# A change to a kernel

A Trainium2 kernel in raw Bass for eight cores. Each change is traced through the code before it is run; then its result is given, and at the end why.

## The reference

~~~python
import jax, jax.numpy as jnp
from jax import lax
import numpy as np
D_MODEL = 2048
BATCH = 16
SEQ = 2048
DEPTH = 2
D_MIX = D_MODEL
GROUP_DIM = 128
N_GROUPS = D_MIX // GROUP_DIM
MLA_WIDTH = D_MIX // 2
V_HEAD_DIM = 128
MLA_HEADS = MLA_WIDTH // V_HEAD_DIM
QK_NOPE_DIM = 128
QK_ROPE_DIM = 64
Q_LORA_RANK = 512
KV_LORA_RANK = 512
ROPE_THETA = 10000.0
Q_BLOCK = 128
CONF_WIDTH = D_MIX // 4
CONF_KERNEL = 31
SC_WIDTH = D_MIX - MLA_WIDTH - CONF_WIDTH
SC_KERNEL = 3
D_FF = 256 * ((8 * D_MODEL // 3 + 255) // 256)
IN_WIDTH = Q_LORA_RANK + KV_LORA_RANK + QK_ROPE_DIM + 2 * CONF_WIDTH + 3 * SC_WIDTH
RMS_EPS = 1e-6
LN_EPS = 1e-5
kernel_name = "hymba_mla_conformer_shortconv_macaron"
def rms_norm(x, g):
    xf = x.astype(jnp.float32)
    y = xf * lax.rsqrt(jnp.mean(xf * xf, axis=-1, keepdims=True) + RMS_EPS)
    return (y * g.astype(jnp.float32)).astype(x.dtype)
def layer_norm(x, g, b):
    xf = x.astype(jnp.float32)
    mu = jnp.mean(xf, axis=-1, keepdims=True)
    d = xf - mu
    var = jnp.mean(d * d, axis=-1, keepdims=True)
    return (d * lax.rsqrt(var + LN_EPS) * g.astype(jnp.float32) + b.astype(jnp.float32)).astype(x.dtype)
def swiglu(x, w_gate, w_up, w_down):
    return (jax.nn.silu(x @ w_gate) * (x @ w_up)) @ w_down
def causal_depthwise_conv(x, w):
    k, c = w.shape
    return lax.conv_general_dilated(
        x, w[:, None, :], window_strides=(1,), padding=[(k - 1, 0)],
        dimension_numbers=("NWC", "WIO", "NWC"), feature_group_count=c)
def rope_tables(seq):
    inv = 1.0 / (ROPE_THETA ** (jnp.arange(0, QK_ROPE_DIM, 2, dtype=jnp.float32) / QK_ROPE_DIM))
    ang = jnp.arange(seq, dtype=jnp.float32)[:, None] * inv[None, :]
    return jnp.cos(ang), jnp.sin(ang)
def apply_rope(x, cos, sin):
    xf = x.astype(jnp.float32)
    half = xf.shape[-1] // 2
    x1, x2 = xf[..., :half], xf[..., half:]
    return jnp.concatenate([x1 * cos - x2 * sin, x2 * cos + x1 * sin], axis=-1).astype(x.dtype)
def mla(c_q, c_kv, k_rope, q_norm, w_uq, kv_norm, w_ukv, cos, sin):
    b, s, _ = c_q.shape
    q = (rms_norm(c_q, q_norm) @ w_uq).reshape(b, s, MLA_HEADS, QK_NOPE_DIM + QK_ROPE_DIM)
    q_nope = q[..., :QK_NOPE_DIM]
    q_rope = apply_rope(q[..., QK_NOPE_DIM:], cos[:, None, :], sin[:, None, :])
    k_rope = apply_rope(k_rope, cos, sin)
    kv = (rms_norm(c_kv, kv_norm) @ w_ukv).reshape(b, s, MLA_HEADS, QK_NOPE_DIM + V_HEAD_DIM)
    k_nope, v = kv[..., :QK_NOPE_DIM], kv[..., QK_NOPE_DIM:]
    scale = (QK_NOPE_DIM + QK_ROPE_DIM) ** -0.5
    outs = []
    for i in range(s // Q_BLOCK):
        q0, q1 = i * Q_BLOCK, (i + 1) * Q_BLOCK
        sc = (jnp.einsum("bqhd,bkhd->bhqk", q_nope[:, q0:q1], k_nope[:, :q1])
              + jnp.einsum("bqhr,bkr->bhqk", q_rope[:, q0:q1], k_rope[:, :q1]))
        sc = sc.astype(jnp.float32) * scale
        qpos = q0 + jnp.arange(Q_BLOCK)[:, None]
        kpos = jnp.arange(q1)[None, :]
        sc = jnp.where(kpos <= qpos, sc, -jnp.inf)
        p = jax.nn.softmax(sc, axis=-1).astype(v.dtype)
        outs.append(jnp.einsum("bhqk,bkhd->bqhd", p, v[:, :q1]))
    o = jnp.concatenate(outs, axis=1)
    return o.reshape(b, s, MLA_HEADS * V_HEAD_DIM)
def conformer_conv(a, g, dw_w, dw_b, ln_g, ln_b):
    u = a * jax.nn.sigmoid(g)
    u = causal_depthwise_conv(u, dw_w) + dw_b
    u = layer_norm(u, ln_g, ln_b)
    return jax.nn.silu(u)
def short_conv(b_gate, c_gate, xs, w):
    return b_gate * causal_depthwise_conv(c_gate * xs, w)
def setup_inputs(seed: int = 0) -> dict:
    key = jax.random.key(seed)
    ks = jax.random.split(key, 24)
    f32 = jnp.float32
    L = DEPTH
    def w(k, shape, fan_in):
        return jax.random.normal(k, shape, f32) * (fan_in ** -0.5)
    def gain(k, shape):
        return 1.0 + 0.02 * jax.random.normal(k, shape, f32)
    def small(k, shape):
        return 0.02 * jax.random.normal(k, shape, f32)
    return {
        "x": jax.random.normal(ks[0], (BATCH, SEQ, D_MODEL), f32),
        "ffn1_norm": gain(ks[1], (L, D_MODEL)),
        "ffn1_w_gate": w(ks[2], (L, D_MODEL, D_FF), D_MODEL),
        "ffn1_w_up": w(ks[3], (L, D_MODEL, D_FF), D_MODEL),
        "ffn1_w_down": w(ks[4], (L, D_FF, D_MODEL), D_FF),
        "mix_norm": gain(ks[5], (L, D_MODEL)),
        "w_in": w(ks[6], (L, D_MODEL, IN_WIDTH), D_MODEL),
        "q_norm": gain(ks[7], (L, Q_LORA_RANK)),
        "w_uq": w(ks[8], (L, Q_LORA_RANK, MLA_HEADS * (QK_NOPE_DIM + QK_ROPE_DIM)), Q_LORA_RANK),
        "kv_norm": gain(ks[9], (L, KV_LORA_RANK)),
        "w_ukv": w(ks[10], (L, KV_LORA_RANK, MLA_HEADS * (QK_NOPE_DIM + V_HEAD_DIM)), KV_LORA_RANK),
        "conf_dw_w": w(ks[11], (L, CONF_KERNEL, CONF_WIDTH), CONF_KERNEL),
        "conf_dw_b": small(ks[12], (L, CONF_WIDTH)),
        "conf_ln_g": gain(ks[13], (L, CONF_WIDTH)),
        "conf_ln_b": small(ks[14], (L, CONF_WIDTH)),
        "sc_w": w(ks[15], (L, SC_KERNEL, SC_WIDTH), SC_KERNEL),
        "mix_out_norm": gain(ks[16], (L, N_GROUPS, GROUP_DIM)),
        "w_o": w(ks[17], (L, D_MIX, D_MODEL), D_MIX),
        "ffn2_norm": gain(ks[18], (L, D_MODEL)),
        "ffn2_w_gate": w(ks[19], (L, D_MODEL, D_FF), D_MODEL),
        "ffn2_w_up": w(ks[20], (L, D_MODEL, D_FF), D_MODEL),
        "ffn2_w_down": w(ks[21], (L, D_FF, D_MODEL), D_FF),
        "final_norm": gain(ks[22], (D_MODEL,)),
    }
def reference(x, ffn1_norm, ffn1_w_gate, ffn1_w_up, ffn1_w_down, mix_norm, w_in,
              q_norm, w_uq, kv_norm, w_ukv, conf_dw_w, conf_dw_b, conf_ln_g, conf_ln_b,
              sc_w, mix_out_norm, w_o, ffn2_norm, ffn2_w_gate, ffn2_w_up, ffn2_w_down,
              final_norm):
    b, s, _ = x.shape
    cos, sin = rope_tables(s)
    widths = [Q_LORA_RANK, KV_LORA_RANK, QK_ROPE_DIM, CONF_WIDTH, CONF_WIDTH, SC_WIDTH, SC_WIDTH, SC_WIDTH]
    split_at = [int(v) for v in np.cumsum(widths)[:-1]]
    h = x
    for l in range(DEPTH):
        h = h + 0.5 * swiglu(rms_norm(h, ffn1_norm[l]), ffn1_w_gate[l], ffn1_w_up[l], ffn1_w_down[l])
        z = rms_norm(h, mix_norm[l]) @ w_in[l]
        c_q, c_kv, k_rope, conf_a, conf_g, sc_b, sc_c, sc_x = jnp.split(z, split_at, axis=-1)
        o_mla = mla(c_q, c_kv, k_rope, q_norm[l], w_uq[l], kv_norm[l], w_ukv[l], cos, sin)
        o_conf = conformer_conv(conf_a, conf_g, conf_dw_w[l], conf_dw_b[l], conf_ln_g[l], conf_ln_b[l])
        o_sc = short_conv(sc_b, sc_c, sc_x, sc_w[l])
        y = jnp.concatenate([o_mla, o_conf, o_sc], axis=-1).reshape(b, s, N_GROUPS, GROUP_DIM)
        y = rms_norm(y, mix_out_norm[l]).reshape(b, s, D_MIX)
        h = h + y @ w_o[l]
        h = h + 0.5 * swiglu(rms_norm(h, ffn2_norm[l]), ffn2_w_gate[l], ffn2_w_up[l], ffn2_w_down[l])
    return rms_norm(h, final_norm)
~~~

## The kernel

This version passes the check below. Parts that the changes do not touch are left out, as marked.

~~~python
import numpy as np
from contextlib import ExitStack
import concourse.bass as bass
import concourse.mybir as mybir
from concourse.bass_utils import run_bass_kernel_spmd
F32 = mybir.dt.float32
BF16 = mybir.dt.bfloat16
ALU = mybir.AluOpType
AF = mybir.ActivationFunctionType
D = 2048
KC = 16
DFF = 5632
FC = 44
NPART = 4
FPP = 11
T = 512
H = 8
NS = 6
NH = 5
NHO = 2
RMS_EPS = 1e-6
# ... lines 22 to 28 stand in the diff
    'win': (29, 2048), 'uq': (8, 1024), 'ukv': (8, 1024), 'wo': (16, 2048),
    'g2': (44, 2048), 'u2': (44, 2048), 'd2': (64, 1408),
}
CAST_N = 4
class Sched:
# ... lines 34 to 42 left out
        self.res = {}
# ... lines 44 to 58 left out
    def _wait(self, eng, stamp):
        sem, key, val, peng = stamp
        if peng == eng:
            if eng == 'pe':
                return
        if val <= 0 or self.seen[eng].get(key, 0) >= val:
            return
        self.h[eng].wait_ge(sem, val)
        self.nwait += 1
        self.seen[eng][key] = val
    def _deps(self, eng, reads, writes):
        need = {}
        def add(stamp):
            k = stamp[1]
            if k not in need or need[k][2] < stamp[2]:
                need[k] = stamp
# ... lines 75 to 85 left out
        for s in need.values():
            self._wait(eng, s)
# ... lines 88 to 96 left out
    def _stamp(self, eng):
        return (self.sem[eng], self.semkey[eng], self.cnt[eng], eng)
    def op(self, eng, name, kw, reads=(), writes=()):
# ... lines 100 to 105 left out
    def mm(self, groups, reads=(), writes=()):
        self._deps('pe', reads, writes)
        ins = None
        for out, pairs, start, stop in groups:
            n = len(pairs)
            for i, (l, r) in enumerate(pairs):
                ins = self.nc.tensor.matmul(out, l, r, start=(start and i == 0), stop=(stop and i == n - 1))
                self.ninst += 1
        self.cnt['pe'] += 1
        ins.then_inc(self.sem['pe'], 1)
        self._commit(self._stamp('pe'), 'pe', reads, writes)
    def dma(self, q, out, in_, reads=(), writes=(), semname='d', serialize=True, commit=True):
        ds = self.dsem.get(semname)
        if ds is None:
            ds = [self._newsem(semname), 0]
            self.dsem[semname] = ds
        if serialize and ds[1] > 0:
            self._wait(q, (ds[0], semname, ds[1], 'dma'))
# ... lines 124 to 128 left out
        stamp = (ds[0], semname, ds[1], 'dma')
        if commit:
            self._commit(stamp, 'dma:' + semname, reads, writes)
        return stamp
    def wait_all_dma(self, eng):
        for name, ds in self.dsem.items():
            if ds[1] > 0:
                self._wait(eng, (ds[0], name, ds[1], 'dma'))
class Step:
    __slots__ = ('loads', 'fn', 'w', 'rel')
    def __init__(self, fn, loads=(), w=0.0, rel=None):
        self.loads = list(loads)
# ... lines 141 to 146 stand in the diff
    out = []
    acc = 0.0
# ... lines 149 to 157 left out
def build(nL, nS, S):
    nc = bass.Bass("TRN2", target_bir_lowering=False, dynamic_dma_scratch_size=8192)
    NT = S // T
    NKB = S // 128
    NV = nS * NT
    NPAR = nL * NPL + 16
    xT = nc.dram_tensor("xT", [NV * KC * 128, T], F32, kind="ExternalInput").ap()
    outT = nc.dram_tensor("outT", [NV * KC * 128, T], F32, kind="ExternalOutput").ap()
    hd = {'x': xT, 'out': outT}
# ... lines 167 to 173 stand in the diff
    wsrc, wdst = {}, {}
    for k, (nsl, W) in KINDS.items():
        wsrc[k] = nc.dram_tensor("w_" + k, [nL * nsl * 128, W], F32, kind="ExternalInput").ap()
        wdst[k] = nc.dram_tensor("b_" + k, [nL * nsl * 128, W], BF16, kind="Internal").ap()
    par_d = nc.dram_tensor("par", [128, NPAR], F32, kind="ExternalInput").ap()
    cst_d = nc.dram_tensor("cst", [128, S], F32, kind="ExternalInput").ap()
    msk_d = nc.dram_tensor("msk", [128, 128], F32, kind="ExternalInput").ap()
    dmat_d = nc.dram_tensor("dmat", [128, 128], F32, kind="ExternalInput").ap()
    with ExitStack() as stack:
        def sb(name, shape, dt):
# ... lines 184 to 190 stand in the diff
        ones = sb("ones", [128, 128], BF16)
        mask = sb("mask", [128, 128], BF16)
        dmat = sb("dmat_sb", [128, 128], F32)
        hin = sb("hin", [128, NH, T], F32)
        hout = sb("hout", [128, NHO, T], F32)
        accM = sb("accM", [128, T], F32)
        accS = sb("accS", [128, T], F32)
        sqt = sb("sqt", [128, 2, T], F32)
        lnt = sb("lnt", [128, T], F32)
        rsM = sb("rsM", [128, T], F32)
# ... lines 201 to 207 stand in the diff
        ubuf = sb("ubuf", [128, 4, T + 32], F32)
        uh = sb("uh", [128, 4, 32], F32)
        cacc = sb("cacc", [128, 4, T], F32)
        mbuf = sb("mbuf", [128, T + 4], F32)
# ... lines 212 to 218 stand in the diff
        krT = sb("krT", [128, S], BF16)
# ... lines 220 to 225 stand in the diff
        c32 = kvb[:, 0:4 * T].rearrange("p (a b) -> p a b", b=T)
        KVW = 4 * HS
# ... lines 228 to 231 left out
        def vkeys(i, a, b):
            return ovl((2 * i + 1) * HS + a // 2, (2 * i + 1) * HS + b // 2)
# ... lines 234 to 239 stand in the diff
            v = rot.get(name, 0)
            rot[name] = v + 1
            return v % n
# ... lines 243 to 249 left out
        def act(out, in_, func, reads, writes, **kw):
            sch.op('act', 'activation', dict(out=out, in_=in_, func=func, **kw), reads, writes)
        def tt(out, in0, in1, op, reads, writes, eng='dve'):
            sch.op(eng, 'tensor_tensor', dict(out=out, in0=in0, in1=in1, op=op), reads, writes)
        def stt(out, in0, scalar, in1, op0, op1, reads, writes):
            sch.op('dve', 'scalar_tensor_tensor',
                   dict(out=out, in0=in0, scalar=scalar, in1=in1, op0=op0, op1=op1), reads, writes)
# ... lines 257 to 260 left out
            sch.op('dve', 'tensor_scalar', kw, reads, writes)
# ... lines 262 to 267 stand in the diff
            nsl, W = KINDS[kind]
            si = nxt('slot', NS)
            r0 = (l * nsl + idx) * 128
# ... lines 271 to 306 stand in the diff
        def rstd_from(ps_ap, pkey, out_ap, okey, scale, eps):
            act(lnt[:, :], ps_ap, AF.Ln, [pkey], ['lnt'], scale=scale, bias=eps)
            act(out_ap, lnt[:, :], AF.Exp, ['lnt'], [okey], scale=-0.5)
        def fin2(bank, rs, rkey, i):
            sch.mm([(ps[:, bank, :], [(ones[:, :], smb[:, i, :])], True, True)],
# ... lines 312 to 321 stand in the diff
        class FFN:
            def __init__(self, which, l, s, t):
# ... lines 324 to 329 left out
                else:
# ... lines 331 to 336 stand in the diff
                if self.src == 'x':
                    for kc in range(KC):
                        st.append(Step(lambda i, kc=kc: sumsq(hin[:, i, :], ('hin', i), accP, 'accP', kc == 0),
                                       [('h', 'x', v, kc)]))
# ... lines 341 to 352 stand in the diff
                            [('hin', i), rk, 'par'], [('xnM', kc)])
# ... lines 354 to 360 left out
                    def g(sl, f=f, box=box):
                        b = bankM()
                        box['g'] = b
                        sch.mm([(ps[:, b, :], [(slots[:, sl, kc * 128:(kc + 1) * 128], xnM[:, kc, :])
                                               for kc in range(KC)], True, True)],
                               reads=[('slot', sl)] + xkM, writes=[('ps', b)])
                        gi = f % 2
                        act(sgt[:, gi, :], ps[:, b, :], AF.Tanh, [('ps', b)], [('sg', gi)], scale=0.5)
                        stt(sgt[:, gi, :], sgt[:, gi, :], 1.0, ps[:, b, :], ALU.add, ALU.mult,
                            [('ps', b), ('sg', gi)], [('sg', gi)])
                    def u(sl, f=f, box=box):
                        b = bankM()
                        sch.mm([(ps[:, b, :], [(slots[:, sl, kc * 128:(kc + 1) * 128], xnM[:, kc, :])
                                               for kc in range(KC)], True, True)],
                               reads=[('slot', sl)] + xkM, writes=[('ps', b)])
                        gi = f % 2
                        tt(actb[:, f, :], ps[:, b, :], sgt[:, gi, :], ALU.mult,
                           [('ps', b), ('sg', gi)], [('act', f)])
# ... lines 379 to 381 left out
            def dn(self):
                st = []
                gk, uk, dk = self.k
                for dc in range(KC):
                    box = {}
                    for q in range(NPART):
                        def d(sl, *hi, dc=dc, q=q, box=box):
# ... lines 389 to 391 left out
                            sch.mm([(ps[:, b, :], [(slots[:, sl, i * 128:(i + 1) * 128], actb[:, q * FPP + i, :])
                                                   for i in range(FPP)], q == 0, q == NPART - 1)],
                                   reads=[('slot', sl)] + [('act', q * FPP + i) for i in range(FPP)],
# ... lines 395 to 400 stand in the diff
                                sumsq(hout[:, o, :], ('hout', o), accM, 'accM', dc == 0)
                                hstore(self.dst, self.v, dc, o)
                        ld = [('w', dk, self.l, q * 16 + dc)]
# ... lines 404 to 407 left out
            def post(self):
# ... lines 409 to 415 stand in the diff
                    for kc in range(KC):
                        def f(i, kc=kc):
                            o = nxt('hout', NHO)
                            stt(hout[:, o, :], hin[:, i, :], pc(fcol + kc), rsP[:, :], ALU.mult, ALU.mult,
                                [('hin', i), 'rsP', 'par'], [('hout', o)])
# ... lines 421 to 429 stand in the diff
            sch.mm([(ps[:, 3, :], [(ones[:, :], sqb[:, i, :])], True, True)],
# ... lines 431 to 434 left out
        def mix_steps(l, s, t):
# ... lines 436 to 444 left out
            def add(fn, loads=(), n=0, rel=None):
                if n:
                    def g(*a):
                        fn(*a)
                        bg(n)
                    st.append(Step(g, loads, 0.0, rel))
# ... lines 451 to 457 stand in the diff
                    sch.op('dve', 'memset', dict(ap=mh[:, :, :], constant=0.0), [], [('mh', j) for j in range(4)])
            add(a0)
            for k2 in range(KC // 2):
                def f(i0, i1, k2=k2):
                    for i, kc in ((i0, 2 * k2), (i1, 2 * k2 + 1)):
                        stt(xnS[:, kc, :], hin[:, i, :], pc(base + 16 + kc), rsS[:, :], ALU.mult, ALU.mult,
                            [('hin', i), 'rsS', 'par'], [('xnS', kc)])
# ... lines 465 to 497 left out
                    def f(sl, j=j):
                        b = win(sl)
                        act(c32[:, j, :], ps[:, b, :], AF.Copy, [('ps', b)], ckeys(j))
                        act(lnb[:, j, :], ps[:, b, :], AF.Square, [('ps', b)], [('lnb', j)])
# ... lines 502 to 527 left out
            for j in range(4):
# ... lines 529 to 546 left out
                def fb(sl, j=j, box=box):
                    b = win(sl)
                    a2, a2k = box['a2']
                    tt(c32[:, j, :], ps[:, b, :], a2, ALU.mult, [('ps', b), a2k], ckeys(j))
# ... lines 551 to 560 stand in the diff
                    i = box['i']
                    sch.mm([(ps[:, 3, :], [(ones[:, :], sqb[:, i, :])], True, True)],
                           reads=[('sqb', i), 'ones'], writes=[('ps', 3)])
# ... lines 564 to 571 stand in the diff
            def proj(h):
                i = h % 2
                r0 = (par2 * H + h) * 128
# ... lines 575 to 584 stand in the diff
                    sch.mm([(ps[:, 3, :], [(slots[:, sl, kc * 256:kc * 256 + 128], cn[:, 0, kc, :]) for kc in range(4)],
# ... lines 586 to 593 left out
                def p2(sl):
                    box['s'] = sl
                    sch.mm([(ps[:, 3, :], [(slots[:, sl, kc * 256:kc * 256 + 128], cn[:, 1, kc, :]) for kc in range(4)],
# ... lines 597 to 603 stand in the diff
                    sch.mm([(ps[:, 3, tb * 128:(tb + 1) * 128],
                             [(cn[:, 1, kc, tb * 128:(tb + 1) * 128], slots[:, sl, kc * 256 + 128:kc * 256 + 256])
                              for kc in range(4)], True, True) for tb in range(4)],
# ... lines 607 to 613 stand in the diff
                add(p1, (), 2, rel=[lq])
# ... lines 615 to 637 left out
            def PV(ix):
# ... lines 639 to 643 left out
                sch.mm([(ps[:, 6, qlo:T], [(Vb[i][:, kb * 128:(kb + 1) * 128], P[:, pi, 0:N])], kb == 0, kb == NK - 1),
                        (ps[:, 7, qlo:T], [(ones[:, :], P[:, pi, 0:N])], kb == 0, kb == NK - 1)],
# ... lines 646 to 651 stand in the diff
            def ln_steps():
# ... lines 653 to 663 left out
                def c3():
# ... lines 665 to 671 left out
                    rstd_from(ta, tk, rsG, 'rsG', 1.0, LN_EPS)
# ... lines 673 to 680 stand in the diff
                        ts(cacc[:, j, :], cacc[:, j, :], pc(base + 184 + j), pc(base + 188 + j), ALU.mult, ALU.add,
# ... lines 682 to 684 left out
                        stt(cacc[:, j, :], ta, 1.0, cacc[:, j, :], ALU.add, ALU.mult, [tk, ('cacc', j)], [('cacc', j)])
# ... lines 686 to 695 stand in the diff
                box = {}
# ... lines 697 to 706 left out
                    group_norm_b(i, oa, ok, h, base + 204 + h)
# ... lines 708 to 716 stand in the diff
            for dc in range(KC):
                def fo(sl, i, dc=dc):
# ... lines 719 to 724 left out
                    hstore('b', v, dc, o)
# ... lines 726 to 732 stand in the diff
        sch.dma('pool', out=mask[:, :], in_=msk_d[:, :], writes=['mask'], semname='c1')
        sch.dma('pool', out=dmat[:, :], in_=dmat_d[:, :], writes=['dmat'], semname='c2')
        for l in range(nL):
            c0 = l * NPL + 56
            ts(par[:, c0:c0 + 124], par[:, c0:c0 + 124], 0.5, None, ALU.mult, None, ['par'], ['par'])
# ... lines 738 to 754 stand in the diff
            gu = F.gu()
# ... lines 756 to 759 left out
            dn = F.dn()
            pr = ffns[n + 1].prep() if n + 1 < len(ffns) else []
# ... lines 762 to 786 stand in the diff
                for i in range(n):
                    wready[(kind, l, i0 + i)] = st_
            return Step(f)
        def casts(kinds, l):
            ls = [[cast_step(k, l, i0) for i0 in range(0, KINDS[k][0], CAST_N)] for k in kinds]
            out = []
            for i in range(max(len(x) for x in ls)):
                for x in ls:
# ... lines 795 to 819 stand in the diff
            plan.append(s_)
            plan += after[i]
        seqW, seqH = [], []
        for si, s_ in enumerate(plan):
            for x in s_.loads:
                (seqW if x[0] == 'w' else seqH).append(x)
        st8 = dict(w=0, h=0, uw=0, uh=0)
        gotW, gotH = [], []
# ... lines 828 to 842 stand in the diff
                    assert iw < len(gotW), x
# ... lines 844 to 870 left out
def prep_shared(inp, nL, S):
# ... lines 872 to 890 left out
    NPAR = nL * NPL + 16
    par = np.zeros((128, NPAR), np.float32)
# ... lines 893 to 922 left out
def run(inputs, nL, n_cores, nS, S, core_ids=None, trace=False):
# ... lines 924 to 931 left out
        xs = x[c * nS:(c + 1) * nS]
# ... lines 933 to 936 left out
    res = run_bass_kernel_spmd(nc, in_maps, core_ids=(core_ids or list(range(n_cores))), trace=trace)
# ... lines 938 to 944 left out
    out, _ = run(inputs, nL=2, n_cores=8, nS=2, S=2048)
    return out
~~~

## The check

Each version is built for the chip and then run in the instruction-level simulator with its race detector on. The run must end, and the outputs must be finite and agree with the reference within bounds. A version can fail by a data race, a semaphore race, a deadlock, NaN or inf, wrong values, a read of memory that it has not written, or a refusal by the build. The simulator fills memory that was never written with NaN and refuses most reads of bytes that still belong to an earlier tile.

## Change 1, to the kernel above

~~~diff
--- before.py
+++ after.py
@@ -22,7 +22,7 @@
 LN_EPS = 1e-5
 SCALE = float(192 ** -0.5)
 NPL = 220
-LAG = 4
+LAG = 6
 MM = 0.216
 KINDS = {
     'g1': (44, 2048), 'u1': (44, 2048), 'd1': (64, 1408),
@@ -141,6 +141,15 @@
         self.fn = fn
         self.w = w
         self.rel = [x for x in self.loads if x[0] == 'w'] if rel is None else rel
+def bisect(xs, x):
+    lo, hi = 0, len(xs)
+    while lo < hi:
+        m = (lo + hi) // 2
+        if xs[m] <= x:
+            lo = m + 1
+        else:
+            hi = m
+    return max(0, lo - 2)
 def spread(base, extra, lo=0.0, hi=1.0):
     n = len(extra)
     tot = sum(s.w for s in base)
@@ -167,7 +176,7 @@
     for n in ('a', 'b', 'c'):
         hd[n] = nc.dram_tensor("h" + n, [NV * KC * 128, T], F32, kind="Internal").ap()
     rsd = {}
-    for n in ('a', 'c'):
+    for n in ('a', 'b', 'c'):
         rsd[n] = nc.dram_tensor("rs" + n, [NV * 128, T], F32, kind="Internal").ap()
     kscr = nc.dram_tensor("kscr", [2 * H * 128, S], BF16, kind="Internal").ap()
     vscr = nc.dram_tensor("vscr", [2 * H * 128, S], BF16, kind="Internal").ap()
@@ -184,7 +193,7 @@
             return stack.enter_context(nc.sbuf_tensor(name, shape, dt))
         xnM = sb("xnM", [128, KC, T], BF16)
         xnS = sb("xnS", [128, KC, T], BF16)
-        actb = sb("actb", [128, FC, T], BF16)
+        actf = sb("actf", [128, FC * T // 2], F32)
         sgt = sb("sgt", [128, 2, T], F32)
         slots = sb("slots", [128, NS, 2048], BF16)
         par = sb("par_sb", [128, NPAR], F32)
@@ -201,7 +210,6 @@
         rsS = sb("rsS", [128, T], F32)
         smb = sb("smb", [128, 3, T], BF16)
         accP = sb("accP", [128, T], F32)
-        rsW = sb("rsW", [128, T], F32)
         rsP = sb("rsP", [128, T], F32)
         rsGt = sb("rsG", [128, T], F32)
         cs = sb("cs_sb", [128, T], F32)
@@ -212,7 +220,7 @@
         mh = sb("mh", [128, 4, 2], F32)
         cn = sb("cn", [128, 2, 4, T], BF16)
         lnb = sb("lnb", [128, 4, T], BF16)
-        sqb = sb("sqb", [128, 2, T], BF16)
+        sqb = sb("sqb", [128, 3, T], BF16)
         qT = sb("qT", [128, 2, T], BF16)
         qrT = sb("qrT", [128, 2, T], BF16)
         kvb = sb("kvb", [128, 4 * S // 2], F32)
@@ -220,6 +228,7 @@
         P = sb("P", [128, 3, T], BF16)
         tmpt = sb("tmpt", [128, 4, T], F32)
         ps = stack.enter_context(nc.psum_tensor("ps", [128, 8, 512], F32))
+        actb = actf[:, :].bitcast(BF16).rearrange("p (f t) -> p f t", t=T)
         HS = S // 2
         Kb = [kvb[:, (2 * i) * HS:(2 * i + 1) * HS].bitcast(BF16) for i in range(2)]
         Vb = [kvb[:, (2 * i + 1) * HS:(2 * i + 2) * HS].bitcast(BF16) for i in range(2)]
@@ -234,6 +243,18 @@
         def ckeys(j):
             return ovl(j * T, (j + 1) * T)
         yT = xnS
+        big = [(kvb[:, i * T:(i + 1) * T], [('kv', 2 * i), ('kv', 2 * i + 1)]) for i in range(4 * HS // T)]
+        big += [(cacc[:, j, :], [('cacc', j)]) for j in range(4)]
+        big += [(tmpt[:, j, :], [('tmp', j)]) for j in range(4)]
+        big += [(ubuf[:, j, 0:T], [('ub', j)]) for j in range(4)]
+        act2 = []
+        for ap, ks in big:
+            hb = ap.bitcast(BF16)
+            act2.append((hb[:, 0:T], ks[0]))
+            act2.append((hb[:, T:2 * T], ks[-1]))
+        act2 += [(cn[:, a, j, :], ('cn', a, j)) for a in range(2) for j in range(4)]
+        act2 += [(krT[:, i * T:(i + 1) * T], ('kr', i)) for i in range(S // T)]
+        act2 += [(qT[:, i, :], ('q', i)) for i in range(2)] + [(qrT[:, i, :], ('qr', i)) for i in range(2)]
         sch = Sched(nc, stack)
         rot = {}
         def nxt(name, n):
@@ -262,6 +283,8 @@
         def pc(c):
             return par[:, c:c + 1]
         wready = {}
+        wbq = []
+        pes = []
         produced = set()
         staged = set()
         def wload(kind, l, idx):
@@ -271,36 +294,43 @@
             if (kind, l, idx) in staged:
                 sch.dma('pool', out=slots[:, si, 0:W], in_=wsrc[kind][r0:r0 + 128, :],
                         writes=[('slot', si)], semname="sslot%d" % si)
-                wready[(kind, l, idx)] = sch.dma(
-                    'sp', out=wdst[kind][r0:r0 + 128, :], in_=slots[:, si, 0:W],
-                    reads=[('slot', si)], semname="wb%d" % (si % 3))
                 staged.discard((kind, l, idx))
+                def wb():
+                    wready[(kind, l, idx)] = sch.dma(
+                        'sp', out=wdst[kind][r0:r0 + 128, :], in_=slots[:, si, 0:W],
+                        reads=[('slot', si)], semname="wb%d" % (si % 3))
+                wbq.append(wb)
+                if len(wbq) > 3:
+                    wbq.pop(0)()
             else:
+                while wbq:
+                    wbq.pop(0)()
                 sch._wait('sp', wready[(kind, l, idx)])
                 sch.dma('sp', out=slots[:, si, 0:W], in_=wdst[kind][r0:r0 + 128, :],
                         writes=[('slot', si)], semname="slot%d" % si)
             return si
         def wok(kind, l, idx):
-            return (kind, l, idx) in staged or (kind, l, idx) in wready
+            return (kind, l, idx) in staged or (kind, l, idx) in wready or len(wbq) > 0
         def hload(buf, v, kc):
             i = nxt('hin', NH)
             r0 = (v * KC + kc) * 128
-            sch.dma('sp', out=hin[:, i, :], in_=hd[buf][r0:r0 + 128, :],
+            sch.dma('pool', out=hin[:, i, :], in_=hd[buf][r0:r0 + 128, :],
                     reads=[('hd', buf, v, kc)], writes=[('hin', i)], semname="hin%d" % i)
             return i
         def hok(buf, v, kc):
             return buf == 'x' or (buf, v, kc) in produced
         def hstore(buf, v, kc, i):
             r0 = (v * KC + kc) * 128
-            sch.dma('sp', out=hd[buf][r0:r0 + 128, :], in_=hout[:, i, :],
+            sch.dma('pool', out=hd[buf][r0:r0 + 128, :], in_=hout[:, i, :],
                     reads=[('hout', i)], writes=[('hd', buf, v, kc)], semname="hout%d" % i)
             produced.add((buf, v, kc))
         def sumsq(src, skey, acc, akey, first):
+            sk = skey if isinstance(skey, list) else [skey]
             if first:
-                act(acc[:, :], src, AF.Square, [skey], [akey])
+                act(acc[:, :], src, AF.Square, sk, [akey])
             else:
                 i = nxt('sqt', 2)
-                act(sqt[:, i, :], src, AF.Square, [skey], [('sqt', i)])
+                act(sqt[:, i, :], src, AF.Square, sk, [('sqt', i)])
                 tt(acc[:, :], acc[:, :], sqt[:, i, :], ALU.add, [akey, ('sqt', i)], [akey])
         def fin1(acc, akey, i):
             act(smb[:, i, :], acc[:, :], AF.Copy, [akey], [('smb', i)])
@@ -312,10 +342,10 @@
                    reads=[('smb', i), 'ones'], writes=[('ps', bank)])
             rstd_from(ps[:, bank, :], ('ps', bank), rs[:, :], rkey, 1.0 / D, RMS_EPS)
         def rs_store(buf, v, rs, rkey):
-            sch.dma('sp', out=rsd[buf][v * 128:(v + 1) * 128, :], in_=rs[:, :],
+            sch.dma('pool', out=rsd[buf][v * 128:(v + 1) * 128, :], in_=rs[:, :],
                     reads=[rkey], writes=[('rsd', buf, v)], semname="rst_" + buf)
         def rs_load(buf, v, rs, rkey):
-            sch.dma('sp', out=rs[:, :], in_=rsd[buf][v * 128:(v + 1) * 128, :],
+            sch.dma('pool', out=rs[:, :], in_=rsd[buf][v * 128:(v + 1) * 128, :],
                     reads=[('rsd', buf, v)], writes=[rkey], semname="rld_" + str(rkey))
         xkM = [('xnM', kc) for kc in range(KC)]
         xkS = [('xnS', kc) for kc in range(KC)]
@@ -331,6 +361,7 @@
                     self.src, self.dst = 'b', 'c'
                 self.gcol = l * NPL + (0 if which == 1 else 32)
                 self.last = which == 2 and l == nL - 1
+                self.final = self.last and self.v == NV - 1
             def prep(self):
                 st = []
                 v = self.v
@@ -341,12 +372,10 @@
                     st.append(Step(lambda: fin1(accP, 'accP', 0)))
                     st.append(Step(lambda: None))
                     st.append(Step(lambda: fin2(bankM(), rsM, 'rsM', 0)))
-                elif self.src == 'c':
-                    st.append(Step(lambda: rs_load('c', v, rsM, 'rsM')))
+                else:
+                    st.append(Step(lambda: rs_load(self.src, v, rsM, 'rsM')))
                     st.append(Step(lambda: None))
-                else:
-                    st.append(Step(lambda: None))
-                rs, rk = (rsM, 'rsM') if self.which == 1 else (rsW, 'rsW')
+                rs, rk = rsM, 'rsM'
                 for kc in range(KC):
                     def f(i, kc=kc):
                         stt(xnM[:, kc, :], hin[:, i, :], pc(self.gcol + kc), rs[:, :], ALU.mult, ALU.mult,
@@ -395,6 +424,12 @@
                                    writes=[('ps', b)])
                             if q == NPART - 1:
                                 i = hi[0]
+                                if self.final:
+                                    ba, bk = big[dc]
+                                    stt(ba, ps[:, b, :], 0.25, hin[:, i, :], ALU.mult, ALU.add,
+                                        [('ps', b), ('hin', i)], bk)
+                                    sumsq(ba, bk, accM, 'accM', dc == 0)
+                                    return
                                 o = nxt('hout', NHO)
                                 stt(hout[:, o, :], ps[:, b, :], 0.25, hin[:, i, :], ALU.mult, ALU.add,
                                     [('ps', b), ('hin', i)], [('hout', o)])
@@ -409,7 +444,16 @@
                 st = [Step(lambda: fin1(accM, 'accM', 1))]
                 st.append(Step(lambda: None))
                 st.append(Step(lambda: fin2(bankM(), rsP, 'rsP', 1)))
-                if not self.last:
+                if self.final:
+                    fcol = nL * NPL
+                    for kc in range(KC):
+                        def f(kc=kc):
+                            ba, bk = big[kc]
+                            stt(ba, ba, pc(fcol + kc), rsP[:, :], ALU.mult, ALU.mult, bk + ['rsP', 'par'], bk)
+                            r0 = (self.v * KC + kc) * 128
+                            sch.dma('sp', out=outT[r0:r0 + 128, :], in_=ba, reads=bk, semname="fin%d" % (kc % 8))
+                        st.append(Step(f))
+                elif not self.last:
                     st.append(Step(lambda: rs_store(self.dst, self.v, rsP, 'rsP')))
                 else:
                     fcol = nL * NPL
@@ -421,9 +465,121 @@
                             hstore('out', self.v, kc, o)
                         st.append(Step(f, [('h', self.dst, self.v, kc)]))
                 return st
+        class Joint:
+            last = False
+            def __init__(self, l, va, vb, first):
+                self.l, self.v, self.first = l, (va, vb), first
+                self.gcol = l * NPL
+            def prep(self):
+                st = []
+                XN = ((xnM, 'xnM'), (xnS, 'xnS'))
+                for z in range(2):
+                    v = self.v[z]
+                    if self.first:
+                        def ld(z=z, v=v):
+                            for kc in range(KC):
+                                r0 = (v * KC + kc) * 128
+                                a, k = self.xbuf(z, kc)
+                                sch.dma('sp', out=a, in_=xT[r0:r0 + 128, :], writes=k, semname="x%d" % (kc % 8))
+                        st.append(Step(ld))
+                for z in range(2):
+                    v = self.v[z]
+                    for kc in range(KC):
+                        if self.first:
+                            def f(kc=kc, z=z):
+                                a, k = self.xbuf(z, kc)
+                                sumsq(a, k, accP, 'accP', kc == 0)
+                            st.append(Step(f))
+                        else:
+                            st.append(Step(lambda i, kc=kc: sumsq(hin[:, i, :], ('hin', i), accP, 'accP', kc == 0),
+                                           [('h', 'x', v, kc)]))
+                    st.append(Step(lambda: fin1(accP, 'accP', 0)))
+                    if not self.first:
+                        st.append(Step(lambda: None))
+                    st.append(Step(lambda: fin2(3, rsM, 'rsM', 0)))
+                    xn, xk = XN[z]
+                    for kc in range(KC):
+                        if self.first:
+                            def f(kc=kc, z=z, xn=xn, xk=xk):
+                                a, k = self.xbuf(z, kc)
+                                stt(xn[:, kc, :], a, pc(self.gcol + kc), rsM[:, :], ALU.mult, ALU.mult,
+                                    k + ['rsM', 'par'], [(xk, kc)])
+                            st.append(Step(f))
+                        else:
+                            def f(i, kc=kc, xn=xn, xk=xk):
+                                stt(xn[:, kc, :], hin[:, i, :], pc(self.gcol + kc), rsM[:, :], ALU.mult, ALU.mult,
+                                    [('hin', i), 'rsM', 'par'], [(xk, kc)])
+                            st.append(Step(f, [('h', 'x', v, kc)]))
+                return st
+            def xbuf(self, z, kc):
+                if z == 0:
+                    return actf[:, kc * T:(kc + 1) * T], [('act', 2 * kc), ('act', 2 * kc + 1)]
+                return big[kc]
+            def ab(self, z, f):
+                if z == 0:
+                    return actb[:, f, :], ('act', f)
+                return act2[f]
+            def gu(self):
+                st = []
+                XN = ((xnM, xkM), (xnS, xkS))
+                for f in range(FC):
+                    def g(sl, f=f):
+                        for z in range(2):
+                            xn, xk = XN[z]
+                            b = nxt('J', 8)
+                            sch.mm([(ps[:, b, :], [(slots[:, sl, kc * 128:(kc + 1) * 128], xn[:, kc, :])
+                                                   for kc in range(KC)], True, True)],
+                                   reads=[('slot', sl)] + xk, writes=[('ps', b)])
+                            act(sgt[:, z, :], ps[:, b, :], AF.Tanh, [('ps', b)], [('sg', z)], scale=0.5)
+                            stt(sgt[:, z, :], sgt[:, z, :], 1.0, ps[:, b, :], ALU.add, ALU.mult,
+                                [('ps', b), ('sg', z)], [('sg', z)])
+                    def u(sl, f=f):
+                        for z in range(2):
+                            xn, xk = XN[z]
+                            b = nxt('J', 8)
+                            sch.mm([(ps[:, b, :], [(slots[:, sl, kc * 128:(kc + 1) * 128], xn[:, kc, :])
+                                                   for kc in range(KC)], True, True)],
+                                   reads=[('slot', sl)] + xk, writes=[('ps', b)])
+                            a, k = self.ab(z, f)
+                            tt(a, ps[:, b, :], sgt[:, z, :], ALU.mult, [('ps', b), ('sg', z)], [k])
+                    st.append(Step(g, [('w', 'g1', self.l, f)], 32 * MM))
+                    st.append(Step(u, [('w', 'u1', self.l, f)], 32 * MM))
+                return st
+            def dn(self):
+                st = []
+                for dc in range(KC):
+                    bb = (4 + 2 * (dc % 2), 5 + 2 * (dc % 2))
+                    for q in range(NPART):
+                        def d(sl, *hi, dc=dc, q=q, bb=bb):
+                            for z in range(2):
+                                b = bb[z]
+                                ks = [self.ab(z, q * FPP + i) for i in range(FPP)]
+                                sch.mm([(ps[:, b, :], [(slots[:, sl, i * 128:(i + 1) * 128], ks[i][0])
+                                                       for i in range(FPP)], q == 0, q == NPART - 1)],
+                                       reads=[('slot', sl)] + [k for _, k in ks], writes=[('ps', b)])
+                                if q == NPART - 1:
+                                    i = hi[z]
+                                    o = nxt('hout', NHO)
+                                    stt(hout[:, o, :], ps[:, b, :], 0.25, hin[:, i, :], ALU.mult, ALU.add,
+                                        [('ps', b), ('hin', i)], [('hout', o)])
+                                    sumsq(hout[:, o, :], ('hout', o), (accM, accS)[z], ('accM', 'accS')[z], dc == 0)
+                                    hstore('a', self.v[z], dc, o)
+                        ld = [('w', 'd1', self.l, q * 16 + dc)]
+                        if q == NPART - 1:
+                            ld += [('h', 'x', self.v[0], dc), ('h', 'x', self.v[1], dc)]
+                        st.append(Step(d, ld, 2 * FPP * MM))
+                return st
+            def post(self):
+                st = []
+                for z in range(2):
+                    st.append(Step(lambda z=z: fin1((accM, accS)[z], ('accM', 'accS')[z], 1 + z)))
+                for z in range(2):
+                    st.append(Step(lambda z=z: fin2(3, rsP, 'rsP', 1 + z)))
+                    st.append(Step(lambda z=z: rs_store('a', self.v[z], rsP, 'rsP')))
+                return st
         rsG = rsGt[:, :]
         def group_norm_a(src, skey):
-            i = nxt('sqb', 2)
+            i = nxt('sqb', 3)
             act(sqb[:, i, :], src, AF.Square, [skey], [('sqb', i)])
             return i
         def group_norm_b(i, src, skey, yc, gcol, eps=RMS_EPS):
@@ -451,7 +607,7 @@
                 else:
                     st.append(Step(fn, loads, 0.0, rel))
             def a0():
-                sch.dma('sp', out=cs[:, :], in_=cst_d[:, g0:g0 + T], writes=['cs'], semname='tab')
+                sch.dma('pool', out=cs[:, :], in_=cst_d[:, g0:g0 + T], writes=['cs'], semname='tab')
                 rs_load('a', v, rsS, 'rsS')
                 if t == 0:
                     sch.op('dve', 'memset', dict(ap=uh[:, :, :], constant=0.0), [], [('uh', j) for j in range(4)])
@@ -551,10 +707,11 @@
                 add(fc, [('w', 'win', l, 17 + j)], 2)
                 add(fx, [('w', 'win', l, 21 + j)], 2)
                 add(fb, [('w', 'win', l, 25 + j)], 2)
+            gas, gbs = [], []
             for j in range(4):
                 box = {}
                 def ga(j=j, box=box):
-                    i = nxt('sqb', 2)
+                    i = nxt('sqb', 3)
                     act(sqb[:, i, :], c32[:, j, :], AF.Square, ckeys(j), [('sqb', i)])
                     box['i'] = i
                 def gb(j=j, box=box):
@@ -564,8 +721,10 @@
                     rstd_from(ps[:, 3, :], ('ps', 3), rsG, 'rsG', 1.0 / 128, RMS_EPS)
                     stt(yT[:, 12 + j, :], c32[:, j, :], pc(base + 204 + 12 + j), rsG, ALU.mult, ALU.mult,
                         ckeys(j) + ['rsG', 'par'], [('xnS', 12 + j)])
-                add(ga, (), 2)
-                add(gb, (), 2)
+                gas.append(ga)
+                gbs.append(gb)
+            for x in (gas[0], gas[1], gbs[0], gas[2], gbs[1], gas[3], gbs[2]):
+                add(x, (), 2)
             NK = 4 * t + 4
             cqk = [('cn', 0, kc) for kc in range(4)]
             ckk = [('cn', 1, kc) for kc in range(4)]
@@ -575,10 +734,10 @@
                 box = {}
                 def p0(sl):
                     if t > 0:
-                        sch.dma('sp', out=Kb[i][:, 0:g0], in_=kscr[r0:r0 + 128, 0:g0],
+                        sch.dma('pool', out=Kb[i][:, 0:g0], in_=kscr[r0:r0 + 128, 0:g0],
                                 reads=[('kd', par2, h, x) for x in range(t)], writes=kkeys(i, 0, g0),
                                 semname="kl%d" % i)
-                        sch.dma('sp', out=Vb[i][:, 0:g0], in_=vscr[r0:r0 + 128, 0:g0],
+                        sch.dma('pool', out=Vb[i][:, 0:g0], in_=vscr[r0:r0 + 128, 0:g0],
                                 reads=[('vd', par2, h, x) for x in range(t)], writes=vkeys(i, 0, g0),
                                 semname="vl%d" % i)
                     box['s'] = sl
@@ -597,7 +756,7 @@
                              True, True)], reads=[('slot', sl)] + ckk, writes=[('ps', 3)])
                     act(Kb[i][:, g0:g0 + T], ps[:, 3, :], AF.Copy, [('ps', 3)], kkeys(i, g0, g0 + T))
                     if t < NT - 1:
-                        sch.dma('sp', out=kscr[r0:r0 + 128, g0:g0 + T], in_=Kb[i][:, g0:g0 + T],
+                        sch.dma('pool', out=kscr[r0:r0 + 128, g0:g0 + T], in_=Kb[i][:, g0:g0 + T],
                                 reads=kkeys(i, g0, g0 + T), writes=[('kd', par2, h, t)], semname="ks%d" % i)
                 def p3():
                     sl = box['s']
@@ -607,7 +766,7 @@
                            reads=[('slot', sl)] + ckk, writes=[('ps', 3)])
                     act(Vb[i][:, g0:g0 + T], ps[:, 3, :], AF.Copy, [('ps', 3)], vkeys(i, g0, g0 + T))
                     if t < NT - 1:
-                        sch.dma('sp', out=vscr[r0:r0 + 128, g0:g0 + T], in_=Vb[i][:, g0:g0 + T],
+                        sch.dma('pool', out=vscr[r0:r0 + 128, g0:g0 + T], in_=Vb[i][:, g0:g0 + T],
                                 reads=vkeys(i, g0, g0 + T), writes=[('vd', par2, h, t)], semname="vs%d" % i)
                 lq, lkv = ('w', 'uq', l, h), ('w', 'ukv', l, h)
                 add(p0, [lq], 2, rel=[])
@@ -646,6 +805,7 @@
                        reads=[('p', pi), 'ones'] + vkeys(i, kb * 128, (kb + 1) * 128),
                        writes=[('ps', 6), ('ps', 7)])
             proj(0)
+            add(gbs[3], (), 2)
             proj(1)
             add(lambda: S_(0), (), 2)
             add(lambda: S_(1), (), 2)
@@ -673,8 +833,11 @@
                     for j in range(4):
                         tt(cacc[:, j, :], cacc[:, j, :], rsG, ALU.mult, [('cacc', j), 'rsG'], [('cacc', j)])
                 add(c0)
+                add(lambda: None)
                 add(c1)
+                add(lambda: None)
                 add(c3)
+                c4s, c5s = [], []
                 for j in range(4):
                     box = {}
                     def c4(j=j, box=box):
@@ -686,10 +849,15 @@
                         box['i'] = group_norm_a(cacc[:, j, :], ('cacc', j))
                     def c5(j=j, box=box):
                         group_norm_b(box['i'], cacc[:, j, :], ('cacc', j), 8 + j, base + 204 + 8 + j, 4.0 * RMS_EPS)
-                    add(c4)
-                    add(c5)
+                    c4s.append(c4)
+                    c5s.append(c5)
+                for x in (c4s[0], c4s[1], None, c5s[0], c4s[2], c5s[1], c4s[3], c5s[2], None, c5s[3]):
+                    add(x if x else (lambda: None))
+            late = []
             for ix in range(len(flat)):
                 h, kb = flat[ix]
+                if kb == 3 and late:
+                    add(late.pop(0), (), 2)
                 if kb < NK - 1:
                     add(lambda ix=ix: (PV(ix), S_(ix + 2)), (), 2)
                     continue
@@ -708,9 +876,13 @@
                 add(fl, (), 2)
                 if h + 2 < H:
                     proj(h + 2)
+                    add(fgn)
+                elif h < H - 1:
+                    late.append(fgn)
                 else:
                     add(lambda: None)
-                add(fgn)
+                    add(lambda: None)
+                    add(fgn)
                 if h == 4:
                     ln_steps()
             ykeys = xkS
@@ -726,7 +898,8 @@
                 add(fo, [('w', 'wo', l, dc), ('h', 'a', v, dc)])
             add(lambda: fin1(accS, 'accS', 2))
             add(lambda: None)
-            add(lambda: fin2(3, rsW, 'rsW', 2))
+            add(lambda: fin2(3, rsS, 'rsS', 2))
+            add(lambda: rs_store('b', v, rsS, 'rsS'))
             return st
         sch.op('dve', 'memset', dict(ap=ones[:, :], constant=1.0), [], ['ones'])
         sch.dma('pool', out=par[:, :], in_=par_d[:, :], writes=['par'], semname='c0')
@@ -738,17 +911,18 @@
         units = [(l, s, t) for l in range(nL) for s in range(nS) for t in range(NT)]
         N = len(units)
         lag = min(LAG, NV - 2)
-        order = [(1, u) for u in range(lag)]
+        npair = 2 if lag >= 4 else 1
+        order = [('J', p) for p in range(npair)] + [(1, u) for u in range(2 * npair, lag)]
         for u in range(N):
             if u + lag < N:
                 order.append((1, u + lag))
             order.append((2, u))
-        ffns = [FFN(w, *units[u]) for w, u in order]
+        ffns = [Joint(0, 2 * u, 2 * u + 1, u == 0) if w == 'J' else FFN(w, *units[u]) for w, u in order]
         for k in ('g1', 'u1', 'd1'):
             for idx in range(KINDS[k][0]):
                 staged.add((k, 0, idx))
         M = list(ffns[0].prep())
-        start, dns, end = {}, {}, {}
+        start, dns, end, prv = {}, {}, {}, {}
         post = []
         for n, F in enumerate(ffns):
             start[order[n]] = len(M)
@@ -762,25 +936,27 @@
             M += spread(dn, pr, 0.08, 0.92)
             end[order[n]] = len(M)
             post = F.post()
+            if n:
+                prv[order[n]] = order[n - 1]
         M += post
+        for p in range(npair):
+            for u in (2 * p, 2 * p + 1):
+                start[(1, u)], end[(1, u)] = start[('J', p)], end[('J', p)]
         cum = [0.0]
         for s_ in M:
             cum.append(cum[-1] + s_.w)
         after = [[] for _ in M]
-        def place(steps, lo, hi):
-            a, b = cum[lo], cum[hi]
+        def at(x):
+            return bisect(cum, x)
+        def place(steps, a, b):
             n = len(steps)
-            p = lo
             for j, s_ in enumerate(steps):
-                x = a + (b - a) * (j + 0.5) / n
-                while p < hi - 1 and cum[p + 1] < x:
-                    p += 1
-                after[p].append(s_)
+                after[min(len(M) - 1, at(a + (b - a) * (j + 0.5) / n))].append(s_)
         def cast_step(kind, l, i0):
             nsl, W = KINDS[kind]
             n = min(CAST_N, nsl - i0)
             def f():
-                sch._wait('pool', sch._stamp('pe'))
+                sch._wait('pool', pes[max(0, len(pes) - 14)])
                 r0 = (l * nsl + i0) * 128
                 st_ = sch.dma('pool', out=wdst[kind][r0:r0 + n * 128, :], in_=wsrc[kind][r0:r0 + n * 128, :],
                               semname="cast%d" % nxt('cast', 7), commit=False)
@@ -795,25 +971,31 @@
                     if i < len(x):
                         out.append(x[i])
             return out
-        wend = {}
-        wst = {}
+        UW = (2 * FC * KC + NPART * KC * FPP) * MM
+        a0 = cum[end[('J', npair - 1)]] + 2.0
+        z0 = cum[dns[(2, N - 2)]] - 4.0
+        lo = a0
+        wst, wnd = {}, {}
         for u in range(N):
-            prv = (1, u + lag) if u + lag < N else (2, u - 1)
-            wend[u] = dns[prv]
-            wst[u] = max(wend[u - 1] if u else dns[(1, lag - 1)], end[(1, u)] + 4)
+            lo = max(lo, cum[end[(1, u)]] + 8.0)
+            hi = min(a0 + (z0 - a0) * (u + 1) / N, cum[dns[prv[(2, u)]]] - 4.0)
+            wst[u], wnd[u] = lo, hi
+            assert hi - lo > 0.4 * UW, (u, lo, hi)
+            lo = hi
         mixk = lambda l: casts(('win',), l) + casts(('uq', 'ukv'), l) + casts(('wo',), l)
         f2k = lambda l: casts(('g2', 'u2'), l) + casts(('d2',), l)
-        place(mixk(0), end[(1, 0)], wst[0] if wst[0] > end[(1, 0)] + 40 else wst[0])
-        place(f2k(0), start[(1, min(2, lag - 1))], start[(2, 0)])
+        place(mixk(0), 0.2 * a0, 0.6 * a0)
+        place(f2k(0), 0.55 * a0, cum[start[(2, 0)]] - 0.5 * UW)
         for l in range(1, nL):
             u0 = l * NV
-            place(casts(('g1', 'u1'), l) + casts(('d1',), l), start[(2, u0 - NV)], start[(1, u0)] - 70)
-            place(mixk(l), start[(1, u0)] - 60, wst[u0] - 40)
-            place(f2k(l), start[(1, u0)], start[(2, u0)] - 40)
+            place(casts(('g1', 'u1'), l) + casts(('d1',), l), cum[start[(2, u0 - NV)]] - 0.7 * UW,
+                  cum[start[(1, u0)]] - 0.5 * UW)
+            place(mixk(l), cum[start[(1, u0)]] - 0.5 * UW, wst[u0] - 0.5 * UW)
+            place(f2k(l), cum[start[(1, u0)]], cum[start[(2, u0)]] - 0.5 * UW)
         for u in range(N):
-            place(mix_steps(*units[u]), wst[u], wend[u])
+            place(mix_steps(*units[u]), wst[u], wnd[u])
         plan = []
-        marks = set(v_ for k_, v_ in enumerate(sorted(start.values())) if k_ % 6 == 0)
+        marks = set(v_ for k_, v_ in enumerate(sorted(set(start.values()))) if k_ % 6 == 0)
         for i, s_ in enumerate(M):
             if i in marks:
                 plan.append(Step(sch.new_epoch))
@@ -828,15 +1010,16 @@
         pos = {id(x): n for n, x in enumerate(seqW)}
         freed = [False] * len(seqW)
         def pump():
+            while st8['h'] < len(seqH) and st8['h'] - st8['uh'] < NH and hok(*seqH[st8['h']][1:]):
+                gotH.append(hload(*seqH[st8['h']][1:]))
+                st8['h'] += 1
             while st8['w'] < len(seqW) and st8['w'] - st8['uw'] < NS and wok(*seqW[st8['w']][1:]):
                 gotW.append(wload(*seqW[st8['w']][1:]))
                 st8['w'] += 1
-            while st8['h'] < len(seqH) and st8['h'] - st8['uh'] < NH and hok(*seqH[st8['h']][1:]):
-                gotH.append(hload(*seqH[st8['h']][1:]))
-                st8['h'] += 1
         iw = ih = 0
         for s_ in plan:
             pump()
+            pes.append(sch._stamp('pe'))
             args = []
             for x in s_.loads:
                 if x[0] == 'w':
~~~

### Trace

1. The diff in order.
- `LAG` 4 to 6; a `bisect` helper; a new DRAM buffer `rsd['b']`.
- `actb` becomes a bf16 view of `actf`; `rsW` goes; `sqb` has 3 buffers.
- `big` and `act2` alias kvb, cacc, tmpt, ubuf, cn, krT, qT and qrT.
- Write-backs are deferred through `wbq`; h, rs, K and V DMAs move to the pool queue; `sumsq` takes key lists.
- FFN reads its rstd through `rs_load(self.src, ...)`; the final unit keeps its output in `big`.
- `Joint` handles two units at once on banks 0 to 7.
- Mixer: `gas`/`gbs` are reordered and `gbs[3]` moves behind `proj(0)`; the LN and group-norm steps move; `rs_store('b', ...)` is added.
- Planner: joint order, `at`, `place`, casts waiting on `pes`, new windows; `pump` serves h first.

2. `actf`: 44*512/2 = 11264 fp32, the same bytes as before. `xbuf(0, kc)` covers fp32 [512kc, 512kc+512), which is bf16 rows 2kc and 2kc+1, matching the two `act` keys. kc = 15 ends at 8192, inside. SBUF growth is 1 KiB for `sqb` less 2 KiB for `rsW`, so space is not in question.

3. Does `act2` hold 44 entries? With S = 2048, HS = 1024, so kvb gives 4096/512 = 8 `big` entries, then 4+4+4 more: 20 fp32 buffers, 40 halves. Eight `cn` tiles make 48, and f = 43 uses `('cn',0,3)`. The kv keys assume a granularity of 256 fp32. The body of `ovl` is left out, so nothing is concluded against it.

4. Can a slot be overwritten before its deferred write-back? Load n appends `wb`; load n+3 makes the length 4 and pops n. Slot n is reused at load n+6. The first unstaged load empties `wbq` before reading `wready`. In J0 all weight loads are staged, and the next ones belong to J1 with the same names, so `len(wbq) > 0` admits no weight that lacks a write-back. Closed by `while wbq: wbq.pop(0)()`.

5. Queues. A DMA moved to pool keeps its keys and its own semaphore name, and `dma` waits for that semaphore's previous full value through `self._wait(q, ...)`. The Trainium skill's page "DMA: Bandwidth & Descriptors" says that only the full completion increment shows the data landed, and that two DMAs sharing a semaphore in flight are unsafe. The serialised wait meets both. Waits name stamps already issued in trace order, so moving queues creates no cycle.

6. Order and windows. NV = 8, lag = 6, npair = 2, giving J0, J1, (1,4), (1,5), (1,6), (2,0), (1,7), (2,1), and so on. UW = 2112*0.216 = 456.2. In UW units a0 is 4.004 and z0 is about 30.66, so each mixer window is about 1.666. u=0 runs 4.00 to 5.67 while its bound is dns of (1,6), 6.67. u=8 runs 17.33 to 19.00 with (1,8) ended at 11. u=15 runs 28.99 to 30.66 with (1,15) ended at 25. The assertion `> 0.4 * UW` holds, and mixer u ends before the prep of (2,u) loads `rsd['b']`.

7. Joint banks. gu rotates over 8 banks, each written and read inside one step. dn keeps partial sums in 4,5 or 6,7 while the next joint prep uses bank 3. The mixer starts at `end[J1] + 2.0`, after those sums are read. `bankM` is left out. Tracked `('ps', b)` keys order each bank's reads after the matmuls that write it and the next matmuls after those reads; in `g` the `('sg', z)` key orders the two reads by ACT and DVE.

8. The final unit writes `big[0..15]`: 8 kv, 4 cacc, 4 tmp, distinct. The last mixer step lies before dns of (2,14), so no mixer step remains to use them.

9. `sqb` rotation: ga0, ga1, ga2 take three successive buffers and ga3 takes the first again, after gb0 has read it. The squares reach their matmuls intact, including the one gb3 consumes after `proj(0)`.

10. Does `proj(0)` touch what `gbs[3]` still reads? gb3 computes `stt(yT[:, 12 + j, :], c32[:, j, :], ...)` with j=3. `c32 = kvb[:, 0:4 * T]`, so c32[3] is kvb fp32 [1536, 2048). `Vb[0]` is `kvb[:, HS:2*HS]`, fp32 [1024, 2048), viewed as 2048 bf16 columns. c32[3] is therefore Vb[0] columns 1024 to 2047.
 - t=0: `proj(0)` writes K0 and V0 columns 0 to 511; V0 takes fp32 [1024,1280). c32[3] is untouched.
 - t=1: V0 columns 0 to 1023 take fp32 [1024,1536). Untouched.
 - t=2: g0 = 1024. p0 loads columns 0 to 1023, then p3 executes `act(Vb[i][:, g0:g0 + T], ...)` on columns 1024 to 1535, which is fp32 [1536,1792): the first 256 tokens of c32[3].
 - t=3: p0 loads columns 0 to 1535 and p3 writes 1536 to 2047. All of c32[3] is replaced.

11. Could the key tracking save it? `ckeys(3)` and `vkeys` overlap, but gb3 is traced after p3, so its dependency makes it wait for the V write and then read the new bytes. It is an ordered read of wrong contents, hence no race. Before the change every gb came ahead of `proj(0)`. For the earlier gbs that remains so: gb0 to gb2 are added before it. With S = 2048 from the entry call, the overlap is real for t=2 and t=3 of every sequence and layer.

12. Size of the error. Two bf16 V values read as one fp32 are finite, near the odd column's V value. The rstd comes from correct squares, so yT[15] becomes finite unrelated data: one of 16 groups, for 768 of 2048 tokens, in both layers, then through `w_o` into the residual. That is roughly a few tenths against a residual of order one, far above bf16 rounding.

13. Weighing. The build, windows, slots and semaphores close on the printed lines. The c32[3] overwrite is fixed by trace order, so it occurs on every schedule. The forecast is a run that ends with finite but wrong outputs in the later tokens. The remaining doubt is a check run at a smaller S, where Vb[0] does not reach c32[3].

Verdict before the run: it gives wrong values (chance of passing: 10 in 100).

### Result

The version gave wrong values.

~~~text
output 0 (16, 2048, 2048): relative error 2.056e-01 (under 2e-2 is asked for); farthest at (0, 1133, 1369): 0.7800161838531494 for -1.283796787261963
~~~

## Trying a fix

Step 10 found this fault: `add(gbs[3], (), 2)` reads `c32[3]` after `proj(0)` has overwritten it. Output 0 is farthest off at token 1133, position 109 of t=2, inside the 256 clobbered tokens; 2.056e-01 fits step 12. The read must precede `proj(0)`.

~~~diff
--- before.py
+++ after.py
@@ -724,5 +724,5 @@
                 gas.append(ga)
                 gbs.append(gb)
-            for x in (gas[0], gas[1], gbs[0], gas[2], gbs[1], gas[3], gbs[2]):
+            for x in (gas[0], gas[1], gbs[0], gas[2], gbs[1], gas[3], gbs[2], gbs[3]):
                 add(x, (), 2)
             NK = 4 * t + 4
@@ -806,5 +806,4 @@
                        writes=[('ps', 6), ('ps', 7)])
             proj(0)
-            add(gbs[3], (), 2)
             proj(1)
             add(lambda: S_(0), (), 2)
~~~

All four `gbs` now read `c32` before `proj(0)` loads or writes `Kb[0]` and `Vb[0]`, and the tracked keys make those writes wait. `gas[3]` still reuses its `sqb` buffer after `gbs[0]`, and `gbs[2]` still separates it from `gbs[3]`. The step count and the space are unchanged. A smaller wrong value could hide behind 2.056e-01, perhaps in the delayed `fgn` for h=6, whose buffer rotation is partly left out; the error's size makes that unlikely. Chance of passing: 90 in 100.

The patched version passed the check.

The pass confirms the cause and the order; the patched version was not run on a chip. The patch cures the fault and gives up only the placement of `gbs[3]` behind `proj(0)`. "The read must precede `proj(0)`" is too strong: a separate buffer for `c32[3]` would also serve. The forecast's doubt about `fgn` was a guess at left-out lines, and the check found no fault there. That the tracked keys make the writes of `proj(0)` wait for the four `gbs` rests on `ovl`, whose body is left out; the pass with the race detector on agrees with it.

## Why change 1 failed

The deciding rule comes from the code: dependencies follow the order in which steps are traced, so a reader traced after a writer gets the new bytes. Before the change, the loop added each `gb` right after its `ga`, ahead of `proj(0)`, and that order, with the waits that the overlapping keys give the later writes, kept `c32[3]` intact until it was read. A chip would execute the same ordered read, so it would be harmed too (not run).

The trace in hindsight. The forecast was right, and step 10 decided it by laying `c32[3]` over `Vb[0]` for each t. Step 11 rightly expected an ordered wrong read and no race. The count of 768 directly damaged tokens per sequence and layer holds, as do UW = 456.2 and the mixer windows of about 1.666 UW. The size in step 12 was an estimate, and the reported error agrees with it. The output has 2048 tokens, which settles the doubt in step 13 about a smaller S. Steps 3 and 7 noted that `ovl` and `bankM` are left out. The trace named no second fault, and the patched version passed with the planner margins 2.0 and 8.0 unchanged.

To carry over. When a change moves a read of a buffer past other steps to fill idle time, map every alias of that buffer in bytes and check each tile index, because the overlap may begin only at later ones. Overlapping dependency keys order the accesses but do not preserve the old contents.
